# A change to a kernel

A Trainium2 kernel in Tile. Each change is traced through the code before it is run; then its result is given, and at the end why.

## The inputs

From the reference program:

~~~python
D_MODEL = 1024
BATCH = 1
SEQ = 512
DEPTH = 1
HG_HEADS = 8
HG_DK = 128
HG_DV = D_MODEL // HG_HEADS
HG_CHUNK = 32
NSA_HEADS = 8
NSA_GROUPS = 2
NSA_REP = NSA_HEADS // NSA_GROUPS
NSA_DK = 128
NSA_DV = 128
CMP_BLOCK = 32
CMP_STRIDE = 16
CMP_HIDDEN = 128
SLC_BLOCK = 64
SLC_TOPK = 16
WINDOW = 512
Q_BLOCK = 64
FORCE_SCORE = 1e4
REL_BUCKETS = 32
REL_MAX_DIST = 128
N_GROUPS = 4
EXP_PER_GROUP = 8
N_EXPERTS = N_GROUPS * EXP_PER_GROUP
TOPK_IN_GROUP = 2
D_EXPERT = D_MODEL // 2
MOE_BLOCK = 128
ALPHA = (2 * DEPTH) ** 0.25
BETA = (8 * DEPTH) ** -0.25
SPLITS = (HG_HEADS * HG_DK, HG_HEADS * HG_DK, HG_HEADS * HG_DV, HG_HEADS * HG_DV,
          NSA_HEADS * NSA_DK,
          NSA_GROUPS * NSA_DK, NSA_GROUPS * NSA_DV,
          NSA_GROUPS * NSA_DK, NSA_GROUPS * NSA_DV,
          NSA_GROUPS * NSA_DK, NSA_GROUPS * NSA_DV,
          3 * NSA_HEADS, D_MODEL, D_MODEL)
D_IN = sum(SPLITS)
kernel_name = 'hybrid_hgrn2_nsa_hmoe_block'
~~~

The reference program's inputs, by name, type and shape:

~~~text
x: float32 [1, 512, 1024]
c: float32 [1, 1024]
ada_w: float32 [1, 1024, 6144]
ada_b: float32 [1, 6144]
w_in: float32 [1, 1024, 8728]
b_in: float32 [1, 8728]
hg_lb_logits: float32 [2, 1024]
hg_norm_w: float32 [1, 1024]
cmp_pos_k: float32 [1, 32, 128]
cmp_w1_k: float32 [1, 4096, 128]
cmp_b1_k: float32 [1, 128]
cmp_w2_k: float32 [1, 128, 128]
cmp_pos_v: float32 [1, 32, 128]
cmp_w1_v: float32 [1, 4096, 128]
cmp_b1_v: float32 [1, 128]
cmp_w2_v: float32 [1, 128, 128]
rel_bias: float32 [8, 32]
w_br_hg: float32 [1, 1024, 1024]
w_br_nsa: float32 [1, 1024, 1024]
w_out: float32 [1, 1024, 1024]
ln1_g: float32 [1, 1024]
ln1_b: float32 [1, 1024]
router_grp_w: float32 [1, 1024, 4]
router_grp_b: float32 [1, 4]
router_exp_w: float32 [1, 1024, 32]
router_exp_b: float32 [1, 32]
exp_w1: float32 [1, 32, 1024, 512]
exp_w3: float32 [1, 32, 1024, 512]
exp_w2: float32 [1, 32, 512, 1024]
ln2_g: float32 [1, 1024]
ln2_b: float32 [1, 1024]
~~~

## The kernel

This version passes the check below. Parts that the changes do not touch are left out, as marked.

~~~python
import math
from contextlib import ExitStack
import numpy as np
import concourse.bass as bass
import concourse.tile as tile
from concourse import mybir
from concourse.bass import ds
from concourse._compat import with_exitstack
import concourse._compat as _compat
def _warn_once_fixed(msg, *args, **kwargs):
    pass
_compat.warn_once_per_call_stack = _warn_once_fixed
_compat.log.warn_once_per_call_stack = _warn_once_fixed
try:
    import concourse.bass as _b
    _b.log.warn_once_per_call_stack = _warn_once_fixed
except Exception:
    pass
F32 = mybir.dt.float32
F32R = mybir.dt.float32r
BF = mybir.dt.bfloat16
I32 = mybir.dt.int32
U32 = mybir.dt.uint32
AF = mybir.ActivationFunctionType
OP = mybir.AluOpType
AX = mybir.AxisListType
T, D = 512, 1024
NT = T // 128
KT = D // 128
HQ, HF, HI, HG, NQ = 0, 1024, 2048, 3072, 4096
KC, VC, KS, VS, KW, VW, NG, MGH, MGN = 5120, 5376, 5632, 5888, 6144, 6400, 6656, 6680, 7704
D_IN = 8728
NEG = -1e30
ALPHA = 2 ** 0.25
NE, FE = 32, 512
NOV = 20
SCALE = 128 ** -0.5
C_ID, C_TRI, C_IOTA, C_VAL, C_N = 0, 128, 256, 512, 513
# ... lines 39 to 55 left out
LOADS = [4, 4, 4, 4]
LN_D1, LN_D2 = 9000, 4500
MOD_F = 2
MOD_G = 2
SMALL = (8, 9)
PS_B = [0, 0]
SPREAD = [1, 1, 1, 13]
GK = 5
ORDER = [7, 0, 8, 1, 9, 2, 3, 10, 4, 5, 6]
ATT_D0, ATT_D1, ATT_D3 = 2500, [4500, 5000, 6500, 8000], 1300
CLOSE = [(0, "VV"), (2, "AVP"), (3, "AVP"), (1, "VV"), (4, "AVP"), (6, "AVP"), (5, "VV"), (7, "VV")]
class Weave:
    def __init__(self, cap=2):
        self.clk = 0.0
        self.cap = cap
        self.active = []
        self.pending = []
        self.done = set()
    def spawn(self, name, gen):
        self.pending.append((name, gen))
    def background(self, name, gen):
        self.active.append([self.clk, name, gen])
        self.cap += 1
    def fill(self):
        while len(self.active) < self.cap and self.pending:
            name, gen = self.pending.pop(0)
            self.active.append([self.clk, name, gen])
    def step(self, s):
        try:
            d = next(s[2])
            s[0] = self.clk + (d or 0.0)
        except StopIteration:
            self.active.remove(s)
            self.done.add(s[1])
            if s[1] == "late":
                self.cap -= 1
    def poll(self):
        while True:
            self.fill()
            ready = [s for s in self.active if s[0] <= self.clk]
            if not ready:
                return
            self.step(ready[0])
    def upto(self, name, there):
        while not there() and name not in self.done:
            while all(s[1] != name for s in self.active):
                name_, gen = self.pending.pop(0)
                self.active.append([self.clk, name_, gen])
            s = next(s for s in self.active if s[1] == name)
            self.clk = max(self.clk, s[0])
            self.step(s)
    def drain(self, names=None):
        while True:
            self.fill()
            left = {s[1] for s in self.active} | {n for n, _ in self.pending}
            if not left or (names is not None and not left & set(names)):
                return
            s = min(self.active, key=lambda x: x[0])
            self.clk = max(self.clk, s[0])
            self.step(s)
@with_exitstack
def hybrid_kernel(ctx, tc, a, out, dbg=None, stop=None):
    nc = tc.nc
    dbg = dbg or {}
    def probe(name, ap):
        if name in dbg:
            nc.gpsimd.dma_start(dbg[name], ap)
    ctx.enter_context(tc.manual_schedule())
    cp = ctx.enter_context(tc.tile_pool(name="cp", bufs=1))
    big = ctx.enter_context(tc.tile_pool(name="big", bufs=1))
    pp = ctx.enter_context(tc.tile_pool(name="pp", bufs=1, space=bass.MemoryType.PSUM))
    dr = ctx.enter_context(tc.tile_pool(name="dr", bufs=1, space=bass.MemoryType.DRAM))
    W = Weave()
    def Q(name, dt=F32):
        return big.tile([128, 1024], dt, name=name, tag="Q", bufs=36)
    def S(name, dt=F32):
        return big.tile([128, 512], dt, name=name, tag="S", bufs=24)
    def PS(name):
        return pp.tile([128, 512], F32, name=name, tag="ps", bufs=8)
    def small(name, w, dt=F32, bufs=2, tag=None):
        return cp.tile([128, w], dt, name=name, tag=tag or name, bufs=bufs)
    V, A, P_, PE = nc.vector, nc.scalar, nc.gpsimd, nc.tensor
    def mm(o, l, r, start, stop, pos=None):
        n = 1
        for st, c in r.ap[1:]:
            n *= c
        if r.dtype == F32:
            W.clk += max(110, 1.67 * n) if pos is None else max(54, 0.5 * n)
        elif r.dtype == F32R and n < 256:
            W.clk += 213
        else:
            W.clk += max(40, 0.42 * n)
        if pos is None:
            PE.matmul(o, l, r, start=start, stop=stop)
        else:
            PE.matmul(o, l, r, start=start, stop=stop, tile_position=pos)
    def tr(o, i, idn):
        W.clk += 107
        PE.transpose(o, i, idn)
# ... lines 155 to 161 left out
    cst = cp.tile([128, C_N], F32, name="cst")
# ... lines 163 to 180 left out
    ones = cp.tile([128, 128], F32, name="ones")
    V.memset(ones, 1.0)
    eps = cp.tile([128, 2], F32, name="eps")
# ... lines 184 to 198 left out
    def sigmoid(dst, src, nbias):
        A.activation(dst, src, AF.Exp, bias=nbias, scale=-1.0)
        A.activation(dst, dst, AF.Ln, bias=1.0)
        A.activation(dst, dst, AF.Exp, scale=-1.0)
# ... lines 203 to 207 left out
        def __init__(self, view, c0, n=256, kt=KT, raw=False, early=False):
            self.view, self.c0, self.n, self.kt, self.raw, self.early = view, c0, n, kt, raw, early
            self.kp = {128: 8, 256: 4, 280: 2}[n]
            self.np = kt // self.kp
            self.w, self.h, self.l = [], [], []
        def fetch1(self):
            kp, n, j = self.kp, self.n, len(self.w)
            w = Q("wst")[:, :kp * n].rearrange("p (k n) -> p k n", k=kp)
            nc.sync.dma_start(w, self.view[:, j * kp:(j + 1) * kp, self.c0:self.c0 + n])
            self.w.append(w)
        def fetch(self):
            while len(self.w) < self.np:
                self.fetch1()
        def split1(self, sub=None):
            kp, n, j = self.kp, self.n, len(self.h)
            wh = Q("wh", F32R)[:, :kp * n].rearrange("p (k n) -> p k n", k=kp)
            wl = Q("wl", F32R)[:, :kp * n].rearrange("p (k n) -> p k n", k=kp)
            if self.early:
                P_.tensor_mul(self.w[j], self.w[j], g1b[:, None, self.c0:self.c0 + n].to_broadcast([128, kp, n]))
            A.activation(wh, self.w[j], AF.Copy)
            (sub or V).tensor_sub(wl, self.w[j], wh.bitcast(F32))
            self.h.append(wh)
            self.l.append(wl)
        def split(self):
            while len(self.h) < self.np and not self.raw:
                self.split1()
        def H(self, k, c, m):
            return self.h[k // self.kp][:, k % self.kp, c:c + m]
        def L(self, k, c, m):
            return self.l[k // self.kp][:, k % self.kp, c:c + m]
    def three_k(ps, lh, ll, rh, rl, k, kt=KT):
        for j, (l, r) in enumerate(((lh, rh), (lh, rl), (ll, rh))):
            mm(ps, l(k), r(k), start=k == 0 and j == 0, stop=k == kt - 1 and j == 2)
    def proj_T(b, c, ps, sh=None, sl=None, ks=range(KT)):
        for k in ks:
            three_k(ps, lambda k: b.H(k, c, 128), lambda k: b.L(k, c, 128), sh or hh, sl or hl, k)
            if k % 2 == 1:
                yield
    def proj_tok(b, ps, i, sh=None, sl=None, n=None):
        sh, sl, n = sh or hh, sl or hl, n or b.n
        for k in range(KT):
            three_k(ps, lambda k: sh(k)[:, i * 128:(i + 1) * 128], lambda k: sl(k)[:, i * 128:(i + 1) * 128],
                    lambda k: b.H(k, 0, n), lambda k: b.L(k, 0, n), k)
            if k % 4 == 3:
                yield
    g1b = None
    def halves(name):
        q = [Q(name, F32R).rearrange("p (k t) -> p k t", k=2) for _ in range(4)]
        return lambda k: q[k // 2][:, k % 2, :]
# ... lines 257 to 275 left out
        for i, (b, body, pre) in enumerate(jobs):
# ... lines 277 to 291 left out
    def ada_fetch(c):
        t = []
        for s in range(2):
            u = []
            for j in range(2):
                w = Q("adaw").rearrange("p (k n) -> p k n", k=4)
                nc.sync.dma_start(w, ada[:, 4 * j:4 * j + 4, s * 1024 + c * 256:s * 1024 + (c + 1) * 256])
                u.append(w)
            t.append(u)
        adw.append(t)
# ... lines 302 to 314 left out
    cT = cp.tile([128, KT], F32, name="cT")
    ce = small("ce", KT, bufs=1)
    modb = cp.tile([128, 2, 8], F32, name="modb")
    def c_silu():
        sigmoid(ce, prow[:, 16:24], 0.0)
        V.tensor_mul(cT, ce, prow[:, 16:24])
        V.tensor_copy(modb[:, 0, :], prow[:, 0:8])
        V.tensor_scalar(modb[:, 1, :], prow[:, 8:16], 1.0, None, op0=OP.add)
    xT = [Q("xT").rearrange("p (k t) -> p k t", k=2) for _ in range(4)]
    stats = {}
    def x_norm(i):
        mv, rs = stats[i]
        V.scalar_tensor_tensor(rs[:, 1:2], mv[:, 0:1], -1.0, rs[:, 0:1], op0=OP.mult, op1=OP.mult)
        A.activation(xt[i], xt[i], AF.Identity, bias=rs[:, 1:2], scale=rs[:, 0:1])
    def x_transposed(i):
        for k4 in range(2):
            pt = PS("pxT")
            for k in range(4):
                tr(pt[:, k * 128:(k + 1) * 128], xt[i][:, (4 * k4 + k) * 128:(4 * k4 + k + 1) * 128], ident)
            src = pt.rearrange("p (k t) -> p k t", k=4)
            V.tensor_copy(xT[2 * k4][:, :, i * 128:(i + 1) * 128], src[:, 0:2])
            A.activation(xT[2 * k4 + 1][:, :, i * 128:(i + 1) * 128], src[:, 2:4], AF.Copy)
# ... lines 337 to 346 left out
    colT = cp.tile([128, 94], F32, name="colT")
    V.tensor_copy(colT, prow2[:, :94])
    b1k, b1v = colT[:, 92:93], colT[:, 93:94]
    ncolT = cp.tile([128, 68], F32, name="ncolT")
    V.tensor_scalar(ncolT, colT[:, :68], -1.0, None, op0=OP.mult)
    def bcol(off):
        j = off // 128 if off < 6656 else 52 + (off - MGH) // 128
        return colT[:, j:j + 1]
    def nbcol(off):
        j = off // 128 if off < 6656 else 52 + (off - MGH) // 128
        return ncolT[:, j:j + 1]
    hh = halves("hh")
    hl = halves("hl")
    modc = cp.tile([128, 2, 8], F32, name="modc")
# ... lines 361 to 366 left out
    def modulation(c):
        for k in range(4):
            for s in range(2):
                for j in range(2):
                    r = 64 * s + 32 * j
                    mm(pg[r:r + 32, 0:256], cT[:, 4 * j + k:4 * j + k + 1].to_broadcast([128, 32]), adw[c][s][j][:, k, :],
                       k == 0, k == 3, pos=(0, r))
        V.tensor_copy(mrow, pg[:, 0:256])
# ... lines 375 to 406 left out
    lb = cp.tile([128, 8], F32, name="lb")
    omlb = cp.tile([128, 8], F32, name="omlb")
    nomlb = cp.tile([128, 8], F32, name="nomlb")
# ... lines 410 to 420 left out
    mod_d = dr.tile([1, 4096], F32, name="mod_d")
# ... lines 422 to 446 left out
    ext_d = dr.tile([8, 640], F32, name="ext_d")
    ext2_d = dr.tile([8, 128, 640], F32, name="ext2_d")
# ... lines 449 to 457 left out
        def bkc(c, n, rows):
            j, o = divmod(c, 512)
            return bk[j][0:rows, o:o + n]
# ... lines 461 to 472 left out
    kcmp = cp.tile([128, 2, 32], F32, name="kcmp")
    V.memset(kcmp[:, :, 31:32], 0.0)
    vcmp = cp.tile([96, 2, 128], F32R, name="vcmp")
# ... lines 476 to 531 left out
    def key_out(ps, col, g, b):
        t = S("kf")
        V.tensor_scalar(t, ps, bcol(col + g * 128), None, op0=OP.add)
        s_ = slice(b * 512, (b + 1) * 512)
        o = g * 256 + b * 128
        A.activation(kTh[g][:, s_], t, AF.Copy)
        V.tensor_sub(kTl[g][:, s_], t, kTh[g][:, s_].bitcast(F32))
        A.activation(k0h[:, o:o + 128], kTh[g][:, b * 512:b * 512 + 128].bitcast(F32), AF.Copy)
        V.tensor_copy(k0l[:, o:o + 128], kTl[g][:, b * 512:b * 512 + 128].bitcast(F32))
# ... lines 541 to 545 left out
    def kw_job(b):
        for g in range(2):
            ps = PS("pk2")
            yield from proj_T(b, g * 128, ps)
            key_out(ps, KW, g, 1)
    vh = [Q("vth", F32R).rearrange("p (i d) -> p i d", i=NT) for _ in range(2)]
    vl = [Q("vtl", F32R).rearrange("p (i d) -> p i d", i=NT) for _ in range(2)]
    gts = cp.tile([128, NT, 24], F32, name="gts")
    def row_bias(col, n, name="hib"):
        bb = small(name, 280, bufs=1)
        P_.dma_start(bb[:, :n], a["b_in"][0:1, col:col + n].to_broadcast([128, n]))
        return bb
    def vs_job(col, q):
        def body(b):
            bb = row_bias(col, b.n)
            for i in range(NT):
                ps = PS("pvs")[:, :b.n]
                yield from proj_tok(b, ps, i)
                t = S("vf")
                V.tensor_add(t[:, :b.n], ps, bb[:, :b.n])
                A.activation(vh[q][:, i, :], t[:, 0:256], AF.Copy)
                V.tensor_sub(vl[q][:, i, :], t[:, 0:256], vh[q][:, i, :].bitcast(F32))
                if b.n > 256:
                    sigmoid(gts[:, i, :], t[:, 256:280], 0.0)
# ... lines 570 to 597 left out
    on = [Q("on").rearrange("p (k t) -> p k t", k=2) for _ in range(4)]
# ... lines 599 to 691 left out
    def hi_job(p):
        def body(b):
            bb = row_bias(HI + p * 256, 256)
            q = Q("v").rearrange("p (i d) -> p i d", i=NT)
            vpair[p] = q
            for i in range(NT):
                ps = PS("pv")[:, 0:256]
                yield from proj_tok(b, ps, i)
                V.tensor_add(q[:, i, :], ps, bb[:, 0:256])
        return body
    def sig_job(p, off, store):
        def body(b):
            for j in range(2):
                h = 2 * p + j
                ps = PS("psg")
                yield from proj_T(b, j * 128, ps)
                t = S("sg")
                sigmoid(t, ps, nbcol(off + h * 128))
                store[h] = t
                if off == HF:
                    hgrn_gates(h)
        return body
    def q_job(p):
        def body(b):
            for j in range(2):
                h = 2 * p + j
                ps = PS("pq")
                yield from proj_T(b, j * 128, ps)
                t = S("qin")
                V.scalar_tensor_tensor(t, ps, bcol(HQ + h * 128), gates[h][0], op0=OP.add, op1=OP.mult)
                pqs[h] = t
                W.spawn(f"hg{p}", hgrn(h))
        return body
    def c4(t):
        return t.rearrange("p (i c j) -> p i c j", i=NT, c=4)
    def bc32(f):
        return f.rearrange("p i c -> p (i c)").rearrange("p (n o) -> p n o", o=1).to_broadcast([128, 16, 32])
    def c16(t):
        return t.rearrange("p (n j) -> p n j", j=32)
# ... lines 731 to 825 left out
    ohh = lambda k: oh_[k // 2][0][:, k % 2, :]
    ohl = lambda k: oh_[k // 2][1][:, k % 2, :]
    onq = {}
    onh = lambda k: onq[k // 2][0][:, k % 2, :]
    onl = lambda k: onq[k // 2][1][:, k % 2, :]
    def on_split(hp):
        th, tl = Q("onh", F32R).rearrange("p (k t) -> p k t", k=2), Q("onl", F32R).rearrange("p (k t) -> p k t", k=2)
        A.activation(th, on[hp], AF.Copy)
        V.tensor_sub(tl, on[hp], th.bitcast(F32))
        onq[hp] = (th, tl)
        for j in range(2):
            probe(f"on{2 * hp + j}", on[hp][:, j, :])
        return
        yield
    def row_bc(name, ap):
        r = Q(name)
        P_.dma_start(r, ap.to_broadcast([128, 1024]))
        return r
    sm2 = cp.tile([128, 2, 8], F32, name="sm2")
    br = cp.tile([128, 36], F32, name="br")
    sel36 = cp.tile([128, 36], F32, name="sel36")
    V.tensor_add(sel36, ident[:, 0:36], ident[:, 64:100])
    l1g = l1b = wr = bfs = None
    def prep():
# ... lines 850 to 864 left out
        V.scalar_tensor_tensor(g1b, g1b, 1.0, gb, op0=OP.add, op1=OP.add)
# ... lines 866 to 869 left out
        V.tensor_tensor(wsv, wr, sm2[:, 0, :].rearrange("p (k o) -> p k o", o=1).to_broadcast([128, 8, 36]), op=OP.mult)
        V.tensor_reduce(wsh[:, 288:324].rearrange("p (n o) -> p n o", o=1), wsv.rearrange("p k n -> p n k"), axis=AX.X, op=OP.add)
        V.tensor_tensor(wr, wr, sm2[:, 1, :].rearrange("p (k o) -> p k o", o=1).to_broadcast([128, 8, 36]), op=OP.mult)
        V.memset(pk0[:, 288:320], 0.0)
        wr = pk0
        bfs = pk0[:, 320:512].bitcast(BF)
        V.memset(bfs[:, 0:128], 1.0)
        V.tensor_sub(bfs[:, 128:256], tri, ident)
# ... lines 878 to 884 left out
    for h in range(2):
        jobs.append((Block(wview, NQ + h * 128, 128), nq_job(h), ["bias"] if h == 0 else ["ck", "cv"]))
    def pair_jobs(p):
        return [(Block(wview, HI + p * 256), hi_job(p), None),
                (Block(wview, HF + p * 256), sig_job(p, HF, sigs), None),
                (Block(wview, HG + p * 256), sig_job(p, HG, sgs), None),
                (Block(wview, HQ + p * 256), q_job(p), None)]
    def spawn_job(f):
        def body(b):
            f()
            yield
        return (None, body, None)
    hj = [j for p in range(4) for j in pair_jobs(p)]
    for hp in range(4):
# ... lines 899 to 901 left out
        jobs += hj[n:n + SPREAD[hp]]
    jobs.insert(5, spawn_job(lambda: W.background("late", late_mod())))
    sgm = {}
    def gate_job(off, ft0):
        def body(b):
            for j in range(2):
                ps = PS("pmg")
                yield from proj_T(b, j * 128, ps)
                t = S("sgm")
                sigmoid(t, ps, nbcol(off + (ft0 + j) * 128))
                sgm[off, ft0 + j] = t
        return body
    mt = {}
    def br_job(off, ft0):
        def body(b):
            for j in range(2):
                ft = ft0 + j
                ps = PS("pbr")
                yield from proj_T(b, j * 128, ps, *((ohh, ohl) if off == MGH else (onh, onl)))
                t = sgm[off, ft]
                V.tensor_mul(t, t, ps)
                if off == MGH:
                    mt[ft] = t
                else:
                    V.tensor_add(t, t, mt[ft])
                    th, tl = S("mh", F32R), S("ml", F32R)
# ... lines 928 to 932 left out
    for off in (MGN, MGH):
        jobs += [(Block(wview, off + ft * 128), gate_job(off, ft), None) for ft in range(0, 8, 2)]
    jobs.append((None, spawn_job(lambda: W.spawn("prep", prep()))[1], ["late"]))
    jobs += [(Block(vbh, ft * 128), br_job(MGH, ft), ["hg0", "hg1", "hg2", "hg3"]) for ft in range(0, 8, 2)]
    jobs += [(None, lambda b, hp=hp: on_split(hp), [f"at{hp}"]) for hp in range(4)]
    jobs += [(Block(vbn, ft * 128), br_job(MGN, ft), ["prep"] if ft == 4 else None) for ft in range(0, 8, 2)]
    wo = [Block(vwo, c * 256, early=True) for c in range(4)]
    mh = lambda k: mt[k][0]
    ml = lambda k: mt[k][1]
    zs, l1st = {}, {}
    def x_rows(i):
        zs[i] = Q("z")
        l1st[i] = small("l1st", 24)
        A.dma_start(zs[i], x2[i * 128:(i + 1) * 128, :])
    def out_piece(b, i, q, width):
        z, o = zs[i], q * 256 % width
        if o == 0:
            out_ps[i] = PS("pyo")[:, 0:width]
        py = out_ps[i]
        yield from proj_tok(b, py[:, o:o + 256], i, mh, ml)
        if o + 256 == width:
            s_ = slice(q * 256 + 256 - width, q * 256 + 256)
            j = q * 256 // width
            V.scalar_tensor_tensor(z[:, s_], z[:, s_], ALPHA, py, op0=OP.mult, op1=OP.add)
            V.bn_stats(l1st[i][:, 6 * j:6 * j + 6], z[:, s_])
    out_ps = {}
    jobs.append((None, spawn_job(lambda: x_rows(0))[1], None))
    jobs += [(wo[q], lambda b, q=q: out_piece(b, 0, q, 512), None) for q in range(4)]
    run_jobs(jobs)
    W.drain()
# ... lines 963 to 973 left out
    gi = cp.tile([128, NT, 8], U32, name="gi")
    ei = cp.tile([128, NT, 8], U32, name="ei")
# ... lines 976 to 979 left out
    ef = cp.tile([128, 2, NT], F32, name="ef")
    pos = cp.tile([128, 2, NT], F32, name="pos")
    acc, xhh, xhl = [], [], []
    prk = PS("prk")
    lk = cp.tile([128, 7, 2, NT], F32, name="lk")
    capt, bst, far, ob, oslots, slots, slots0 = (lk[:, j] for j in range(7))
    hots0 = [S("pm", F32R).rearrange("p (i s) -> p i s", i=2) for _ in range(2)]
    pgx0, stage = [], {i: 0 for i in range(NT)}
    def gather_first(tiles, ks=range(8)):
        if not pgx0:
            pgx0.extend(PS("pgx").rearrange("p (k s) -> p k s", k=2) for _ in range(4))
        for k in ks:
            for i in tiles:
                for j, x in enumerate((xhh, xhl)):
                    mm(pgx0[k // 2][:, k % 2, :], x[i][:, k * 128:(k + 1) * 128], hots0[i // 2][:, i % 2, :],
                       i == 0 and j == 0 and k % 2 == 0, i == NT - 1 and j == 1 and k % 2 == 1)
    def ln(i, z, st):
        last = i == NT - 1
        mv, rs = layer_stats(z, "l1", st, later=True)
        V.scalar_tensor_tensor(z, z, mv[:, 0:1], l1g, op0=OP.subtract, op1=OP.mult)
        st = small("l2st", 12)
        for half in range(2):
            s_ = slice(half * 512, (half + 1) * 512)
            V.scalar_tensor_tensor(z[:, s_], z[:, s_], rs[:, 0:1], l1b[:, s_], op0=OP.mult, op1=OP.add)
            V.bn_stats(st[:, half * 6:(half + 1) * 6], z[:, s_])
        mv, rs = layer_stats(z, "l2", st, later=last)
        xh = Q("xh")
        xv, zv = xh.rearrange("p (k q) -> p q k", k=8), z.rearrange("p (q k) -> p q k", k=8)
        if last:
            for k4 in (0, 4):
                V.tensor_scalar(xv[:, :, k4:k4 + 4], zv[:, :, k4:k4 + 4], mv[:, 0:1], rs[:, 0:1], op0=OP.subtract, op1=OP.mult)
        else:
            A.activation(xv, zv, AF.Identity, bias=rs[:, 1:2], scale=rs[:, 0:1])
        probe(f"x1{i}", z)
# ... lines 1014 to 1017 left out
        for k4 in range(2):
# ... lines 1019 to 1022 left out
            t = S("h2T")
            if last and k4:
                V.tensor_copy(t, pt)
            else:
                A.activation(t, pt, AF.Copy)
            h2.append(t)
# ... lines 1029 to 1032 left out
        xhl.append(tl)
        ac = Q("acc")
        A.activation(ac, z, AF.Copy, scale=ALPHA)
        acc.append(ac)
        stage[i] = 2
        yield 700
# ... lines 1039 to 1071 left out
        V.tensor_tensor(t2, oh2[:, :, i, :], o[:, None, :].to_broadcast([128, 2, 32]), op=OP.mult)
        V.tensor_reduce(pos[:, :, i:i + 1], t2, axis=AX.X, op=OP.add)
        f_, s0 = far[:, :, i], slots0[:, :, i]
        V.tensor_scalar(f_, pos[:, :, i], 64.0, 1e5, op0=OP.is_ge, op1=OP.mult)
# ... lines 1076 to 1080 left out
    def expert_rows(name, e):
        if isinstance(e, int):
            return a[name][0, e].rearrange("(p k) n -> p (k n)", p=128)
        return a[name][0][ds(e, 1)].rearrange("e (p k) n -> p (e k n)", p=128)
    def load_unit(es, lo=0, hi=12, res=None, quarters=False):
        res = res or {n: [[] for _ in es] for n in ("exp_w1", "exp_w3", "exp_w2")}
        for t in range(lo, hi):
            name = ("exp_w1", "exp_w3", "exp_w2")[t // 4]
            for x, e in enumerate(es):
                j = t % 4
                src = expert_rows(name, e)
                if t in SMALL and isinstance(e, int) and e < 2:
                    w = [S("eh") for _ in range(2)]
                    for h in range(2):
                        nc.sync.dma_start(w[h], src[:, j * 1024 + h * 512:j * 1024 + (h + 1) * 512])
                    res[name][x].append(w)
                    continue
                w = Q("ew")
                if quarters and t >= 8:
                    nc.sync.dma_start(w.rearrange("p (k n) -> p k n", k=4),
                                      src.rearrange("p (k n) -> p k n", k=4)[:, :, j * 256:(j + 1) * 256])
                else:
                    nc.sync.dma_start(w, src[:, j * 1024:(j + 1) * 1024])
                res[name][x].append(w)
        return res
    w_first = load_unit((0, 1), 0, LOADS[0])
    for i in range(NT):
        if i:
            load_unit((0, 1), LOADS[i - 1], LOADS[i], w_first)
        width = 512 if i + 1 < NT else 256
        if i + 1 < NT:
            x_rows(i + 1)
# ... lines 1113 to 1120 left out
    for q in range(2):
        P_.dma_start(g2b[q], mod_d[0:1, 3072 + q * 512:3584 + q * 512].to_broadcast([128, 512]))
        P_.dma_start(g2t[q], a["ada_b"][0:1, 5120 + q * 512:5632 + q * 512].to_broadcast([128, 512]))
    W.upto("ln2", lambda: stage[2] >= 2)
    W.upto("ln3", lambda: stage[3] >= 1)
    W.upto("ln2", lambda: stage[2] >= 2.5)
    W.drain(["ln0", "ln1"])
    gather_first([0, 1])
    W.upto("ln2", lambda: stage[2] >= 3)
    W.upto("ln3", lambda: stage[3] >= 2)
    for q in range(2):
        P_.tensor_tensor(g2b[q], g2b[q], g2t[q], op=OP.add)
        P_.tensor_scalar(g2b[q], g2b[q], 1.0, None, op0=OP.add)
    W.drain(["ln2"])
    W.upto("ln3", lambda: stage[3] >= 3)
    gather_first([2], range(GK))
    W.drain()
    gather_first([2], range(GK, 8))
    load_unit((0, 1), 8, 12, w_first)
    gather_first([3])
    xe = [S("xe").rearrange("p (k s) -> p k s", k=2) for _ in range(4)]
    for k in range(8):
        o, s_ = xe[k // 2][:, k % 2, :], pgx0[k // 2][:, k % 2, :]
        if k // 2 % 2:
            V.tensor_scalar(o, s_, sm2[:, 1, k:k + 1], sm2[:, 0, k:k + 1], op0=OP.mult, op1=OP.add)
        else:
            A.activation(o, s_, AF.Identity, bias=sm2[:, 0, k:k + 1], scale=sm2[:, 1, k:k + 1])
    cw = cp.tile([128, 2, NT], F32, name="cw")
# ... lines 1149 to 1153 left out
    def rel_to(src, off):
        rel = small("rel", 8, bufs=4).rearrange("p (c i) -> p c i", c=2)
        V.tensor_scalar(rel, src, off, None, op0=OP.subtract)
        return rel
    def one_hots(rels):
        pm_ = [S("pm", F32R).rearrange("p (i s) -> p i s", i=2) for _ in range(2)]
        for i in range(NT):
            for j, rel in enumerate(rels):
                o = pm_[i // 2][:, i % 2, j * 128:(j + 1) * 128]
                te = small("te", 128)
                V.tensor_scalar(te, iota[:, 0:128], rel[:, 0, i:i + 1], None, op0=OP.is_equal)
                V.scalar_tensor_tensor(o, iota[:, 0:128], rel[:, 1, i:i + 1], te, op0=OP.is_equal, op1=OP.add)
        return pm_, len(rels)
    def gather(ph_):
        pm_, u = ph_
        xe = []
        for k in range(8):
            if k % 2 == 0:
                xe.append(S("xe").rearrange("p (k s) -> p k s", k=2))
            pgx = PS("pgx")[:, 0:128 * u]
            for i in range(NT):
                for j, x in enumerate((xhh, xhl)):
                    mm(pgx, x[i][:, k * 128:(k + 1) * 128], pm_[i // 2][:, i % 2, 0:128 * u], i == 0 and j == 0,
                       i == NT - 1 and j == 1)
            A.activation(xe[k // 2][:, k % 2, 0:128 * u], pgx, AF.Identity, bias=sm2[:, 0, k:k + 1], scale=sm2[:, 1, k:k + 1])
        return xe
    V.tensor_reduce(gs, eg, axis=AX.X, op=OP.add)
    V.tensor_scalar(den, dd, 1.0, None, op0=OP.add)
    V.tensor_mul(den, den, gs)
    V.reciprocal(den, den)
    V.tensor_copy(cw[:, 0, :], den[:, :, 0])
    V.tensor_mul(cw[:, 1, :], den[:, :, 0], dd[:, :, 0])
    probe("cw", cw)
    rels = {-2: rel_to(slots0, 0.0), -1: rel_to(slots0, 128.0)}
    ovf = cp.tile([128, 64], F32, name="ovf")
    ovi = cp.tile([128, 64], I32, name="ovi")
    def sort_experts():
        pcnt = PS("pcnt")
        for j in range(NT):
            mm(pcnt[:, 0:32], onesb, mb[:, j, :], j == 0, j == NT - 1)
        srt = S("srt")
        key, rk, base, cap_, t6, cnt = (srt[:, 32 * j:32 * j + 32] for j in range(6))
        V.tensor_copy(cnt, pcnt[:, 0:32])
        V.scalar_tensor_tensor(key, cnt, 32.0, iota[:, 0:32], op0=OP.mult, op1=OP.subtract)
        V.tensor_scalar(key[:, 0:4], iota[:, 0:4], -1.0, -100.0, op0=OP.mult, op1=OP.add)
        big2 = S("cmpm").bitcast(BF).rearrange("p (e f) -> p e f", e=32)
        V.tensor_tensor(big2, key[:, None, :].to_broadcast([128, 32, 32]),
                        key.rearrange("p (e o) -> p e o", o=1).to_broadcast([128, 32, 32]), op=OP.is_gt)
        V.tensor_reduce(rk.rearrange("p (e o) -> p e o", o=1), big2, axis=AX.X, op=OP.add)
        V.tensor_tensor(big2, rk[:, None, :].to_broadcast([128, 32, 32]),
                        iota[:, 0:32].rearrange("p (e o) -> p e o", o=1).to_broadcast([128, 32, 32]), op=OP.is_equal)
        V.tensor_tensor(big2, big2, iota[:, None, 0:32].to_broadcast([128, 32, 32]), op=OP.mult)
        V.tensor_reduce(ovf[:, 0:32].rearrange("p (j o) -> p j o", o=1), big2, axis=AX.X, op=OP.add)
        V.tensor_copy(ovi[:, 0:32], ovf[:, 0:32])
        t1 = S("t1")[:, :256].rearrange("p (c i e) -> p c i e", c=2, i=NT)
        def look(dst, table):
            V.tensor_tensor(t1, oh2, table[:, None, None, :].to_broadcast([128, 2, NT, 32]), op=OP.mult)
            V.tensor_reduce(dst.rearrange("p c (i o) -> p c i o", o=1), t1, axis=AX.X, op=OP.add)
        V.tensor_scalar(cap_, rk, 2.0, 64.0, op0=OP.is_lt, op1=OP.mult)
        V.tensor_scalar(t6, rk, 12.0, 32.0, op0=OP.is_lt, op1=OP.mult)
        V.tensor_add(cap_, cap_, t6)
        V.tensor_scalar(t6, rk, 28.0, 32.0, op0=OP.is_ge, op1=OP.mult)
        V.scalar_tensor_tensor(cap_, cap_, 32.0, t6, op0=OP.add, op1=OP.add)
        V.tensor_scalar(base, rk, 64.0, 128.0, op0=OP.mult, op1=OP.add)
        V.scalar_tensor_tensor(base, rk, 128.0, base, op0=OP.mult, op1=OP.min)
        V.tensor_scalar(t6, rk, 32.0, 512.0, op0=OP.mult, op1=OP.add)
        V.tensor_tensor(base, base, t6, op=OP.min)
        look(bst, base)
        look(capt, cap_)
        V.tensor_tensor(far, pos, capt, op=OP.is_ge)
        V.tensor_add(slots, bst, pos)
        V.scalar_tensor_tensor(slots, far, 1e5, slots, op0=OP.mult, op1=OP.add)
        probe("slots", slots)
        ov = S("ov")
        need, incl, st0, t5 = ov[:, 0:32], ov[:, 32:64], ov[:, 64:96], ov[:, 96:128]
        V.tensor_sub(t5, cnt, cap_)
        V.tensor_scalar(need, t5, 0.0, None, op0=OP.is_gt)
        for j in range(1, 4):
            V.scalar_tensor_tensor(need, t5, 128.0 * j, need, op0=OP.is_gt, op1=OP.add)
        V.tensor_tensor_scan(incl, need, need, 0.0, OP.add, OP.max)
        V.tensor_sub(st0, incl, need)
        look(ob, st0)
        V.scalar_tensor_tensor(oslots, ob, 128.0, pos, op0=OP.mult, op1=OP.add)
        V.tensor_sub(oslots, oslots, capt)
        V.tensor_scalar(far, far, 1e5, -1e5, op0=OP.mult, op1=OP.add)
        V.tensor_add(oslots, oslots, far)
        le = S("le").bitcast(BF)[:, 0:NOV * 32].rearrange("p (j e) -> p j e", j=NOV)
        V.tensor_tensor(le, incl[:, None, :].to_broadcast([128, NOV, 32]),
                        iota[:, 0:NOV].rearrange("p (j o) -> p j o", o=1).to_broadcast([128, NOV, 32]), op=OP.is_le)
        V.tensor_copy(ovf[:, 32:33], incl[:, 31:32])
        V.tensor_reduce(ovf[:, 33:33 + NOV].rearrange("p (j o) -> p j o", o=1), le, axis=AX.X, op=OP.add)
        V.tensor_copy(ovi[:, 32:33 + NOV], ovf[:, 32:33 + NOV])
    def weighted(rel):
        pw = S("pw").rearrange("p (i s) -> p i s", i=NT)
        tw = S("tw").rearrange("p (i s) -> p i s", i=NT)
        for i in range(NT):
            V.tensor_scalar(pw[:, i, :], iota[:, 0:128], rel[:, 0, i:i + 1], cw[:, 0, i:i + 1], op0=OP.is_equal, op1=OP.mult)
            V.tensor_scalar(tw[:, i, :], iota[:, 0:128], rel[:, 1, i:i + 1], cw[:, 1, i:i + 1], op0=OP.is_equal, op1=OP.mult)
        V.tensor_add(pw, pw, tw)
        return pw
    def unit_mm(ps, lhs, n0, ws, rhs, nk):
        m = 128 // len(ws)
        for k in range(nk):
            for x in range(len(ws)):
                mm(ps[m * x:m * x + m, :], lhs(k)[:, n0 + m * x:n0 + m * x + m], rhs(ws[x], k), k == 0, k == nk - 1,
                   pos=(0, m * x) if m < 128 else None)
    def k1(w, k):
        t = w[k // 2]
        return t[k % 2] if isinstance(t, list) else t[:, (k % 2) * 512:(k % 2 + 1) * 512]
    def up(xe, n0, ws, rhs=k1):
        lhs = lambda k: xe[k // 2][:, k % 2, :]
        p1 = PS("p1")
        unit_mm(p1, lhs, n0, ws["exp_w1"], rhs, 8)
        s1 = S("s1")
        A.activation(s1, p1, AF.Silu)
        p3 = PS("p3")
        unit_mm(p3, lhs, n0, ws["exp_w3"], rhs, 8)
        V.tensor_mul(s1, s1, p3)
        return s1
    def down_lhs(act, pw):
        at_ = PS("pat")
        for ft in range(4):
            tr(at_[:, ft * 128:(ft + 1) * 128], act.rearrange("p (q f) -> p f q", f=4)[:, ft, :], ident)
        aT = S("aT").rearrange("p (f s) -> p f s", f=4)
        A.activation(aT, at_.rearrange("p (f s) -> p f s", f=4), AF.Copy)
        ptw = PS("ptw")
        for i in range(NT):
            tr(ptw[:, i * 128:(i + 1) * 128], pw[:, i, :], ident)
        cs_ = small("cs", 1)
        pT = S("pT", F32R)
        A.activation(act, ptw, AF.Copy, accum_out=cs_)
        V.tensor_scalar(pT, ptw, 0.0, None, op0=OP.not_equal)
        return aT, pT, cs_
    def weighted_halves(py, cs_, c0, n):
        y = S("y")[:, 0:n]
        V.scalar_tensor_tensor(y, py, cs_, g2b[c0 // 512][:, c0 % 512:c0 % 512 + n], op0=OP.mult, op1=OP.mult)
        yh, yl = S("yh", F32R)[:, 0:n], S("yl", F32R)[:, 0:n]
        A.activation(yh, y, AF.Copy)
        V.tensor_sub(yl, y, yh.bitcast(F32))
        return yh, yl
    def down(act, ws, pw, rhs=k1):
        aT, pT, cs_ = down_lhs(act, pw)
        pys = [PS("py") for _ in range(2)]
        m = 128 // len(ws["exp_w2"])
        for k in range(4):
            for half in range(2):
                for x, w in enumerate(ws["exp_w2"]):
                    mm(pys[half][m * x:m * x + m, :], aT[:, k, m * x:m * x + m], rhs(w, 2 * k + half), k == 0, k == 3,
                       pos=(0, m * x) if m < 128 else None)
        ys = [weighted_halves(pys[half], cs_, half * 512, 512) for half in range(2)]
        return pT, ys
    def combine(pT, ys):
        for i in range(NT):
            for half in range(2):
                yh, yl = ys[half]
                pc_ = PS("pcb")
                mm(pc_, pT[:, i * 128:(i + 1) * 128], yh, True, False)
                mm(pc_, pT[:, i * 128:(i + 1) * 128], yl, False, True)
                s_ = slice(half * 512, (half + 1) * 512)
                V.tensor_add(acc[i][:, s_], acc[i][:, s_], pc_)
    def ev(r):
        return nc.sync.value_load(ovi[0:1, r:r + 1], min_val=0, max_val=NE - 1)
    def overflow():
        ocnt = cp.tile([128, 1], F32, name="ocnt")
        V.memset(ocnt, 0.0)
        nonlocal S
        S, s_ring = (lambda name, dt=F32: Q(name, dt)[:, 0:512]), S
        with tc.For_i(0, nblk, 1) as jb:
            ex = nc.sync.value_load(ovi[0:1, ds(jb + 33, 1)], min_val=0, max_val=NE - 1)
            rel = rel_to(oslots, ocnt)
            V.tensor_scalar(ocnt, ocnt, 128.0, None, op0=OP.add)
            pw = weighted(rel)
            xe = gather(one_hots([rel]))
            ow = [S("ow") for _ in range(2)]
            def stream(name):
                def get(k):
                    w = ow[k % 2]
                    nc.sync.dma_start(w, expert_rows(name, ex)[:, k * 512:(k + 1) * 512])
                    return w
                return get
            act = up(xe, 0, {n: [stream(n)] for n in ("exp_w1", "exp_w3")}, lambda w, k: w(k))
            combine(*down(act, {"exp_w2": [stream("exp_w2")]}, pw, lambda w, h: w(h)))
            for i in range(NT):
                V.tensor_reduce(sums[:, i, 0:3], acc[i][:, 0:768].rearrange("p (q n) -> p q n", q=3), axis=AX.X, op=OP.add)
                squares(i, 0)
        S = s_ring
    units = [-2, -1] + ORDER
    todo, hots, nblk = None, None, None
    ws = w_first
    for n, u in enumerate(units):
        pw = weighted(rels.pop(u))
        nxt = units[n + 1:n + 3] if n % 2 == 1 else []
        if nxt:
            for x in nxt:
                rels[x] = rel_to(slots, 128.0 * x)
            hots = one_hots([rels[x] for x in nxt])
        if n == 4:
            nblk = nc.values_load_multi_w_load_instructions(
                ovi[0:1, 32:33], min_val=0, max_val=NOV - 1,
                skip_runtime_bounds_check_because="a sum of fewer blocks than NOV")[1][0]
        act = up(xe, (n % 2) * 128, ws)
        if n == 0:
            sort_experts()
        w_now = ws
        if n + 1 < len(units):
            v_ = units[n + 1]
            if v_ < 0:
                es = (2, 3)
            elif v_ < 2:
                es = (ev(v_),)
            elif v_ < 7:
                es = (ev(2 * v_ - 2), ev(2 * v_ - 1))
            else:
                es = tuple(ev(4 * v_ - 16 + x) for x in range(4))
            ws = load_unit(es, quarters=n + 2 == len(units))
        if todo is not None and n + 1 < len(units):
            combine(*todo)
        if nxt:
            xe = gather(hots)
        if n + 1 < len(units):
            todo = down(act, w_now, pw)
    l2g = row_bc("l2g", a["ln2_g"])
    l2b = row_bc("l2b", a["ln2_b"])
    aT, pT, cs_ = down_lhs(act, pw)
    l3 = cp.tile([128, NT, 6], F32, name="l3")
    sums = cp.tile([128, NT, 4], F32, name="sums")
    sqs = cp.tile([128, NT, 2], F32, name="sqs")
    sq = S("sq")
    nsh = cp.tile([128, NT], F32, name="nsh")
    def squares(i, half):
        A.activation(sq, acc[i][:, half * 512:(half + 1) * 512], AF.Square, bias=nsh[:, i:i + 1],
                     accum_out=sqs[:, i, half:half + 1])
    def quarter_up(q):
        py = PS("py")[:, 0:256]
        m = 128 // len(w_now["exp_w2"])
        for k in range(4):
            for x, w in enumerate(w_now["exp_w2"]):
                mm(py[m * x:m * x + m, :], aT[:, k, m * x:m * x + m], w[q][:, k * 256:(k + 1) * 256], k == 0, k == 3,
                   pos=(0, m * x) if m < 128 else None)
        return py
    def quarter_add(q, y, i):
        o = q % 2 * 256
        terms = [(todo[0], t[:, o:o + 256]) for t in todo[1][q // 2]] + [(pT, t) for t in y]
        pc_ = PS("pcb")[:, 0:256]
        for j, (p_, t) in enumerate(terms):
            mm(pc_, p_[:, i * 128:(i + 1) * 128], t, j == 0, j == 3)
        z = acc[i][:, q * 256:(q + 1) * 256]
        V.tensor_tensor_reduce(out=z, in0=z, in1=pc_, scale=1.0, scalar=0.0, op0=OP.add, op1=OP.add,
                               accum_out=sums[:, i, q:q + 1])
    def norm_scales(t2):
        V.scalar_tensor_tensor(l3[:, t2, 1], sqs[:, t2, 1], 1.0 / D, l3[:, t2, 5], op0=OP.mult, op1=OP.add)
        A.activation(l3[:, t2, 2], l3[:, t2, 1], AF.Ln, bias=eps[:, 0:1])
        A.activation(l3[:, t2, 2], l3[:, t2, 2], AF.Exp, scale=-0.5)
        V.scalar_tensor_tensor(l3[:, t2, 3], l3[:, t2, 0], -1.0, l3[:, t2, 2], op0=OP.mult, op1=OP.mult)
    def close(i, half, how):
        s_ = slice(half * 512, (half + 1) * 512)
        z = acc[i][:, s_]
        if how == "VV":
            V.scalar_tensor_tensor(z, z, l3[:, i, 0:1], l2g[:, s_], op0=OP.subtract, op1=OP.mult)
            V.scalar_tensor_tensor(z, z, l3[:, i, 2:3], l2b[:, s_], op0=OP.mult, op1=OP.add)
        else:
            A.activation(z, z, AF.Identity, bias=l3[:, i, 3:4], scale=l3[:, i, 2:3])
            (V if how[1] == "V" else P_).tensor_mul(z, z, l2g[:, s_])
            (V if how[2] == "V" else P_).tensor_add(z, z, l2b[:, s_])
        nc.sync.dma_start(out[0, i * 128:(i + 1) * 128, s_], z)
    def quarter_y(q, py):
        return weighted_halves(py, cs_, q * 256, 256)
    py = quarter_up(0)
    y = quarter_y(0, py)
    py = quarter_up(1)
    for q in range(3):
        if q == 2:
            squares(0, 0)
            squares(1, 0)
        y, y_ = quarter_y(q + 1, py), y
        for i in range(NT):
            quarter_add(q, y_, i)
        if q < 2:
            py = quarter_up(q + 2)
        if q == 0:
            V.tensor_scalar(nsh, sums[:, :, 0], -1.0 / 256, None, op0=OP.mult)
    squares(2, 0)
    squares(3, 0)
    overflow()
    A.preload_act_table_set("natural_log_exp_and_others")
    V.tensor_reduce(l3[:, :, 4:5], sums[:, :, 0:3], axis=AX.X, op=OP.add)
    for i in range(NT):
        quarter_add(3, y, i)
    V.tensor_add(l3[:, :, 0], sums[:, :, 3], l3[:, :, 4])
    V.scalar_tensor_tensor(l3[:, :, 2], l3[:, :, 0], 1.0 / D, nsh, op0=OP.mult, op1=OP.add)
    V.tensor_mul(l3[:, :, 2], l3[:, :, 2], l3[:, :, 2])
    V.scalar_tensor_tensor(l3[:, :, 5], sqs[:, :, 0], 1.0 / D, l3[:, :, 2], op0=OP.mult, op1=OP.subtract)
    V.tensor_scalar(l3[:, :, 0], l3[:, :, 0], 1.0 / D, None, op0=OP.mult)
    for i in (0, 1):
        squares(i, 1)
    norm_scales(slice(0, 2))
    for i in (2, 3):
        squares(i, 1)
    for j, (piece, how) in enumerate(CLOSE):
        if j == 1:
            norm_scales(slice(2, 4))
        close(piece // 2, piece % 2, how)
_INS = ['x', 'c', 'ada_w', 'ada_b', 'w_in', 'b_in', 'hg_lb_logits', 'hg_norm_w',
# ... lines 1457 to 1460 left out
def kernel(**inputs):
# ... lines 1462 to 1468 left out
    for name, x in [(n, inputs[n]) for n in _INS] + list(const_arrays().items()):
        x = _np.ascontiguousarray(x)
        arrays[f"in_{name}_dram"] = x
        args[name] = nc.dram_tensor(f"in_{name}_dram", x.shape, _mybir.dt.from_np(x.dtype), kind="ExternalInput").ap()
    out = nc.dram_tensor("out_0_dram", (1, T, D), F32, kind="ExternalOutput").ap()
# ... lines 1474 to 1478 left out
~~~

## The check

Each version is built for the chip and then run in the instruction-level simulator with its race detector on. The run must end, and the outputs must be finite and agree with the reference within bounds. A version can fail by a data race, a semaphore race, a deadlock, NaN or inf, wrong values, a read of memory that it has not written, or a refusal by the build. The simulator fills memory that was never written with NaN and refuses most reads of bytes that still belong to an earlier tile. Tile gives a tile its slot at its first write; tiles of one tag take their slots in the order in which the code first writes them, while other ready work may be reordered; a deadlock over slots is found when the kernel is built.

## Change 1, to the kernel above

~~~diff
--- before.py
+++ after.py
@@ -1192,11 +1192,12 @@
         for j in range(NT):
             mm(pcnt[:, 0:32], onesb, mb[:, j, :], j == 0, j == NT - 1)
         srt = S("srt")
-        key, rk, base, cap_, t6, cnt = (srt[:, 32 * j:32 * j + 32] for j in range(6))
+        key, rk, base, cap_, t6, cnt, need, incl, st0, t5 = (srt[:, 32 * j:32 * j + 32] for j in range(10))
         V.tensor_copy(cnt, pcnt[:, 0:32])
         V.scalar_tensor_tensor(key, cnt, 32.0, iota[:, 0:32], op0=OP.mult, op1=OP.subtract)
         V.tensor_scalar(key[:, 0:4], iota[:, 0:4], -1.0, -100.0, op0=OP.mult, op1=OP.add)
-        big2 = S("cmpm").bitcast(BF).rearrange("p (e f) -> p e f", e=32)
+        cmpm = S("cmpm").bitcast(BF)
+        big2 = cmpm.rearrange("p (e f) -> p e f", e=32)
         V.tensor_tensor(big2, key[:, None, :].to_broadcast([128, 32, 32]),
                         key.rearrange("p (e o) -> p e o", o=1).to_broadcast([128, 32, 32]), op=OP.is_gt)
         V.tensor_reduce(rk.rearrange("p (e o) -> p e o", o=1), big2, axis=AX.X, op=OP.add)
@@ -1224,8 +1225,6 @@
         V.tensor_add(slots, bst, pos)
         V.scalar_tensor_tensor(slots, far, 1e5, slots, op0=OP.mult, op1=OP.add)
         probe("slots", slots)
-        ov = S("ov")
-        need, incl, st0, t5 = ov[:, 0:32], ov[:, 32:64], ov[:, 64:96], ov[:, 96:128]
         V.tensor_sub(t5, cnt, cap_)
         V.tensor_scalar(need, t5, 0.0, None, op0=OP.is_gt)
         for j in range(1, 4):
@@ -1237,7 +1236,7 @@
         V.tensor_sub(oslots, oslots, capt)
         V.tensor_scalar(far, far, 1e5, -1e5, op0=OP.mult, op1=OP.add)
         V.tensor_add(oslots, oslots, far)
-        le = S("le").bitcast(BF)[:, 0:NOV * 32].rearrange("p (j e) -> p j e", j=NOV)
+        le = cmpm[:, 0:NOV * 32].rearrange("p (j e) -> p j e", j=NOV)
         V.tensor_tensor(le, incl[:, None, :].to_broadcast([128, NOV, 32]),
                         iota[:, 0:NOV].rearrange("p (j o) -> p j o", o=1).to_broadcast([128, NOV, 32]), op=OP.is_le)
         V.tensor_copy(ovf[:, 32:33], incl[:, 31:32])
@@ -1260,12 +1259,14 @@
     def k1(w, k):
         t = w[k // 2]
         return t[k % 2] if isinstance(t, list) else t[:, (k % 2) * 512:(k % 2 + 1) * 512]
-    def up(xe, n0, ws, rhs=k1):
+    def up(xe, n0, ws, rhs=k1, mid=None):
         lhs = lambda k: xe[k // 2][:, k % 2, :]
         p1 = PS("p1")
         unit_mm(p1, lhs, n0, ws["exp_w1"], rhs, 8)
         s1 = S("s1")
         A.activation(s1, p1, AF.Silu)
+        if mid:
+            mid()
         p3 = PS("p3")
         unit_mm(p3, lhs, n0, ws["exp_w3"], rhs, 8)
         V.tensor_mul(s1, s1, p3)
@@ -1333,14 +1334,13 @@
                 return get
             act = up(xe, 0, {n: [stream(n)] for n in ("exp_w1", "exp_w3")}, lambda w, k: w(k))
             combine(*down(act, {"exp_w2": [stream("exp_w2")]}, pw, lambda w, h: w(h)))
-            for i in range(NT):
-                V.tensor_reduce(sums[:, i, 0:3], acc[i][:, 0:768].rearrange("p (q n) -> p q n", q=3), axis=AX.X, op=OP.add)
-                squares(i, 0)
         S = s_ring
     units = [-2, -1] + ORDER
     todo, hots, nblk = None, None, None
     ws = w_first
+    sort_experts()
     for n, u in enumerate(units):
+        last = n + 1 == len(units)
         pw = weighted(rels.pop(u))
         nxt = units[n + 1:n + 3] if n % 2 == 1 else []
         if nxt:
@@ -1351,9 +1351,7 @@
             nblk = nc.values_load_multi_w_load_instructions(
                 ovi[0:1, 32:33], min_val=0, max_val=NOV - 1,
                 skip_runtime_bounds_check_because="a sum of fewer blocks than NOV")[1][0]
-        act = up(xe, (n % 2) * 128, ws)
-        if n == 0:
-            sort_experts()
+        act = up(xe, (n % 2) * 128, ws, mid=(lambda: combine(*todo)) if last else None)
         w_now = ws
         if n + 1 < len(units):
             v_ = units[n + 1]
@@ -1366,12 +1364,13 @@
             else:
                 es = tuple(ev(4 * v_ - 16 + x) for x in range(4))
             ws = load_unit(es, quarters=n + 2 == len(units))
-        if todo is not None and n + 1 < len(units):
+        if todo is not None and not last:
             combine(*todo)
         if nxt:
             xe = gather(hots)
-        if n + 1 < len(units):
+        if not last:
             todo = down(act, w_now, pw)
+    overflow()
     l2g = row_bc("l2g", a["ln2_g"])
     l2b = row_bc("l2b", a["ln2_b"])
     aT, pT, cs_ = down_lhs(act, pw)
@@ -1392,11 +1391,9 @@
                    pos=(0, m * x) if m < 128 else None)
         return py
     def quarter_add(q, y, i):
-        o = q % 2 * 256
-        terms = [(todo[0], t[:, o:o + 256]) for t in todo[1][q // 2]] + [(pT, t) for t in y]
         pc_ = PS("pcb")[:, 0:256]
-        for j, (p_, t) in enumerate(terms):
-            mm(pc_, p_[:, i * 128:(i + 1) * 128], t, j == 0, j == 3)
+        for j, t in enumerate(y):
+            mm(pc_, pT[:, i * 128:(i + 1) * 128], t, j == 0, j == 1)
         z = acc[i][:, q * 256:(q + 1) * 256]
         V.tensor_tensor_reduce(out=z, in0=z, in1=pc_, scale=1.0, scalar=0.0, op0=OP.add, op1=OP.add,
                                accum_out=sums[:, i, q:q + 1])
@@ -1434,7 +1431,6 @@
             V.tensor_scalar(nsh, sums[:, :, 0], -1.0 / 256, None, op0=OP.mult)
     squares(2, 0)
     squares(3, 0)
-    overflow()
     A.preload_act_table_set("natural_log_exp_and_others")
     V.tensor_reduce(l3[:, :, 4:5], sums[:, :, 0:3], axis=AX.X, op=OP.add)
     for i in range(NT):
~~~

### Trace

1. Hunks in order.
   - `srt` is cut into ten 32-column slices instead of six. `need, incl, st0, t5` move there from the dropped tile `ov`.
   - `cmpm` is named as a bf16 view, and `big2` is a view of it.
   - `le` becomes a view of `cmpm`, so tag S loses two tiles.
   - `up` gains `mid`, called between the Silu and the allocation of `p3`.
   - The loop in `overflow` loses its updates of `sums` and `sqs`.
   - `sort_experts()` moves ahead of the unit loop, and `last` is introduced.
   - On the last unit `combine(*todo)` runs as `mid`.
   - `overflow()` moves to just after the unit loop, before `l2g`, `l2b` and `down_lhs(act, pw)`.
   - `quarter_add` drops the `todo` terms, and its stop is at j == 1.

2. Do the slices fit, and does any new one overwrite a live one? Ten times 32 is 320 columns of the 512 in an S tile. `t5` is 288:320 and `cnt` is 160:192, so `V.tensor_sub(t5, cnt, cap_)` reads two slices disjoint from its output. `cap_` was finished by the second `scalar_tensor_tensor`, and nothing later writes `cnt`. The scan reads `need` (192:224) and writes `incl` (224:256). All ten are disjoint and stay fp32.

3. Does `le` destroy something still wanted in `cmpm`? An S tile is 512 fp32 words, so 1024 bf16. `big2` uses all of them and `le` uses 20 × 32 = 640. The last reader of `big2` is the reduce into `ovf[:, 0:32]`, which precedes `le` on the same engine. Both views are of one tile, so Tile's access history orders the overwrite behind that reduce. The counts in `le` are 0 or 1, as before, and the reduce output `ovf` is fp32. This closes.

4. Does the earlier `sort_experts()` read anything not yet written? It reads `mb`, `onesb`, `oh2`, `pos` and `iota`. `gather_first([3])` and `W.drain()` come before it in the code, and the old call stood after only one `weighted` and one `up`, neither of which writes those names. It writes `bst`, `capt`, `far`, `ob`, `slots`, `oslots`, `ovf` and `ovi`. `rels` for -2 and -1 are built from `slots0`, a separate slice of `lk`, on lines above the new call. The first expert read is `ev` at n = 1 (v_ = 7, so `ovi` columns 12 to 15), after `ovi[:, 0:32]` is written. At n = 0, v_ = -1 gives the static pair (2, 3). `nblk` is still loaded at n = 4. No missing producer.

5. Could the new order starve tag S or PSUM? At the sort the printed live S tiles are `xe` 4, the `eh` halves 2 × 2 × 2 = 8, possibly `g2b` 2, then `srt`, `cmpm` and `t1`: 17 of 24. Previously `pw` and `s1` were also live and two more tiles were taken. Some S users are in left-out lines, but the sort's own demand falls. `pcnt` takes one bank before `p1`; its reader is the copy to `cnt`, which needs nothing from `up`. No cycle arises.

6. Trace `mid` on the last unit. There are 2 + 11 = 13 units, so n = 12 and u = 6. At n = 11 `todo = down(act, w_now, pw)` was set from unit 5, after `combine` consumed unit 4's. At n = 12 the lambda reads that `todo`; `combine` is skipped later by `not last`, and `down` too. So unit 5 is combined once. Is a PSUM bank held in a cycle? `p1` is complete and read by Silu before `mid`; the eight `pcb` tiles each need two matmuls and one vector add into `acc`; `p3` is allocated afterwards. None of those adds waits for `p3`. The `pT` and `yh`/`yl` tiles live only until there.

7. Does the sum stay whole? `quarter_y` returns `(yh, yl)`, so `quarter_add` issues two matmuls with start at j = 0 and stop at j = 1 into a fresh `pcb`. Under the Trainium skill's PSUM rule, the first matmul clears the written bits of the bank and overwrites, and the second adds. Unit 6 thus enters through `pT`; unit 5 is already in `acc`. No term is lost or doubled.

8. Now `overflow()` at its new place. What stays live across the loop? `act` and `pw` (S tiles), and the last unit's `exp_w2`: two experts × 4 = 8 Q tiles, needed by `quarter_up` later. Previously those weights were finished by then. Inside, `S` is redirected to Q, so the question is whether 36 Q slots suffice. Printed residents: `acc` 4, and `xhh`/`xhl` probably 8 (their allocations are left out). With the weights that is 20, leaving 16. `exp_w1` and `exp_w3` free up once `up` ends, and `up` does not wait for the loop.

9. Count one trip. `pw`, `tw` and two `pm`: 4; after the gather, `pw` + `xe` 4 = 5; in `up`, `ow` 2 and `s1` make 8. In `down`, `xe` is done: `aT`, `pT`, `ow` 2 and six y tiles give at most 10, with `s1` 11. Even all 2 + 2 + 4 + 2 + 1 + 1 + 1 + 6 = 19 never live together, since `tw`, `pm` and `xe` are last read before the ys are written. Peak 11 against 16. The slot question closes; `l2g` and `l2b` are now taken after the loop, when room is greater.

10. Names in the loop: `rel`, `pw`, `xe`, `act` are locals of `overflow`, so the outer `act` and `pw` survive. `sums`, `squares` and `nsh` are defined only after the new call, but their uses were removed from the body. `oslots`, `ovi`, `sm2`, `g2b`, `cw` and `nblk` all exist. `S = s_ring` restores the allocator before `sq`.

11. Are the statistics right without the removed recomputation? The loop now finishes `acc` before any `quarter_add`, so each `accum_out=sums[:, i, q:q + 1]` sees the overflow rows. `nsh` is set after q = 0 for all four i. `squares(0, 0)` runs at q == 2, when columns 0:512 of each `acc` hold quarters 0 and 1. Squares 2 and 3 follow. The sum of `sums[:, :, 0:3]` reads only written columns. Nothing later alters `acc` half 0 before `close`.

12. Loop edges: weight DMAs issued before the loop are consumed after it. Tile generates the semaphores, and the reset at a back edge stands behind a drain and barrier; no hand-made wait was removed. The ACT table preload still precedes the closing `Ln`/`Exp`.

13. Forecast: no fault was found. The riskiest new access is the last unit's `exp_w2`, with `act` and `pw`, held across the dynamic loop that draws from Q. It closes through the peak of 11 tiles against about 16 slots, with `S, s_ring = (lambda ...), S` sparing the S ring. The remaining doubt is the left-out allocations.

Verdict before the run: it passes the check (chance of passing: 88 in 100).

### Result

The version deadlocked.

~~~text
DeadlockException: Deadlock detected!
Tile pw_10814 (needed by I-10790, BassTileLoopBlock from kernel.py::1322) is waiting for a slot of tag 'Q' of pool 'big' (bufs=36); only 20 of that tag's slots are held (by acc_6756, acc_6935, acc_7118, acc_7244, ew_10530, ew_10532, ew_10534, ew_10536, ew_10538, ew_10540, ew_10542, ew_10544, xhh_6752, xhh_6931, xhh_7114, xhh_7240, xhl_6753, xhl_6932, xhl_7115, xhl_7241), but this control-flow block can't start until as many are free as its body uses.
If the tiles on a line above must be live at the same time, raise bufs= for their tag or give some of them another tag.
  line 1470, in kernel: with _tile.TileContext(nc) as tc:
~~~

## Trying a fix

The message says that `pw_10814`, first Q tile of the loop block, cannot get in while 20 of 36 slots are held: `acc` 4, `xhh` and `xhl` 8, `ew` 8. That leaves 16. The body draws `pw`, `tw`, two `pm`, four `xe`, two `ow`, `s1`, `aT`, `pT` and six y tiles: 19. Step 9 met the 19 and set a peak of 11 against the 16, yet the block waits for what its body uses. Moving `overflow()` ahead of `quarter_up` set this off, since the last unit's `exp_w2` is then still held. The repair must bring the body to 16 or fewer. Each redirected `S` tile wastes half a Q tile, so pairing halves by dtype gives 6 for twelve F32 tiles and 4 for seven F32R ones. This keeps the new order and needs no S slots, whose holders are partly left out.

~~~diff
--- before.py
+++ after.py
@@ -1319,5 +1319,13 @@
         V.memset(ocnt, 0.0)
         nonlocal S
-        S, s_ring = (lambda name, dt=F32: Q(name, dt)[:, 0:512]), S
+        spare = {}
+        def paired(name, dt=F32):
+            key = dt == F32
+            if key in spare:
+                return spare.pop(key)
+            q = Q(name, dt)
+            spare[key] = q[:, 512:1024]
+            return q[:, 0:512]
+        S, s_ring = paired, S
         with tc.For_i(0, nblk, 1) as jb:
             ex = nc.sync.value_load(ovi[0:1, ds(jb + 33, 1)], min_val=0, max_val=NE - 1)
~~~

The body now draws 10 Q tiles against 16 free slots, so the block can start even if none is reused within a trip. Both halves of a tile live until the later of the two is finished, and ten distinct slots absorb that. The halves are disjoint and keep their dtype. The remaining risk is a second fault behind this one, such as a wait on PSUM banks at the block or a wrong sum, neither of which the printed code shows. Chance of passing: 84 in 100.

The patched version passed the check.

The run confirms that pairing the halves lets the block start and that the outputs stay within bounds; it was not run on a chip. It does not measure that the block asked for 19 slots: any need from 17 up would give the same message. The patch cures the fault for the check and keeps every part of the change. A smaller body was not the only possible repair, though the try says that the body must come to 16 or fewer: by the same count of 19, three more slots free at the block's start would also have sufficed. It gives up early release: a Q slot is held until both of its halves are done.

## Why change 1 failed

The message states the deciding rule: a control-flow block cannot start until as many slots are free as its body uses. Reuse inside a trip did not lower that number enough here.

In the passing kernel `quarter_up(3)` had been issued before `overflow()`, so the last `exp_w2` tiles could be released. There `acc`, `xhh`/`xhl`, `l2g` and `l2b` make 14, leaving 22 for the 19.

On a chip. The build stops while the instructions are being ordered, so no program exists and nothing reaches a chip.

The trace in hindsight. Step 9 went wrong. It counted 19 tiles and then set the number aside: "Even all 2 + 2 + 4 + 2 + 1 + 1 + 1 + 6 = 19 never live together", closing on "Peak 11 against 16". It assumed without checking that a slot freed inside a trip lowers what the block must find free at its start. Step 8's 20 held and 16 left were right, so the deciding comparison was already on the page.

Step 13 repeats the false closing, and its remark that the redirection spares the S ring looks at the wrong tag. A comparison with the old call site would have helped: step 8 noted that those weights were finished earlier but did not recount the old margin. The trace named no fault at all. The patched version passed with the body's Q tiles cut to 10 by pairing and the order of the loop left as the change had it.

To carry over. When a dynamic loop in Tile is moved, then for each tag with at least as many slots as its body draws tiles, compare all the tiles drawn, not their peak of live tiles, with the slots free at its start. Where, as here, `manual_schedule` fixes the order of every engine, count as held every tile written before the loop whose last use is in the loop or after it.
